# A change to a kernel

A Trainium2 kernel in raw Bass. Each change is traced through the code before it is run; then its result is given, and at the end why.

## The inputs

From the reference program:

~~~python
D_MODEL = 1024
BATCH = 1
SEQ = 256
DEPTH = 2
GRID_W = 64
CTX_LEN = 256
EPS = 1e-6
N_MOD = 6
HEAD_DIM = 64
N_Q_HEADS = 8
N_KV_HEADS = 2
Q_PER_KV = N_Q_HEADS // N_KV_HEADS
WINDOW = 128
ATTN_BLOCK = 128
BAND = 3 * ATTN_BLOCK
ROPE_BASE = 10000.0
FNET_GROUPS = 4
FNET_GROUP_DIM = 128
FNET_WIDTH = FNET_GROUPS * FNET_GROUP_DIM
HYENA_WIDTH = 512
HYENA_ORDER = 2
SHORT_CONV = 3
FILTER_EMB = 33
FILTER_BANDS = (FILTER_EMB - 1) // 2
FILTER_HIDDEN = 64
DECAY_TARGET = 1e-2
FAST_DECAY_PCT = 0.3
SLOW_DECAY_PCT = 1.5
ATTN_WIDTH = N_Q_HEADS * HEAD_DIM
KV_WIDTH = N_KV_HEADS * HEAD_DIM
N_BRANCHES = 3
Q_OFF = 0
K_OFF = Q_OFF + ATTN_WIDTH
V_OFF = K_OFF + KV_WIDTH
F_OFF = V_OFF + KV_WIDTH
H_OFF = F_OFF + FNET_WIDTH
G_OFF = H_OFF + (HYENA_ORDER + 1) * HYENA_WIDTH
IN_WIDTH = G_OFF + N_BRANCHES * D_MODEL
N_EXPERTS = 16
N_GROUPS = 4
EXPERTS_PER_GROUP = N_EXPERTS // N_GROUPS
TOP_K = 2
EXPERT_FF = 1024
EXPERT_BLOCK = 128
~~~

The reference program's inputs, by name, type and shape:

~~~text
x: float32 [1, 256, 1024]
c: float32 [1, 1024]
ctx: float32 [1, 256, 1024]
c_ctx: float32 [1024]
w_mod: float32 [2, 1024, 6144]
b_mod: float32 [2, 6144]
norm_mix: float32 [2, 1024]
norm_ffn: float32 [2, 1024]
w_in: float32 [2, 1024, 5888]
attn_sink: float32 [2, 8]
conv_w: float32 [2, 3, 1536]
conv_b: float32 [2, 1536]
filt_w1: float32 [2, 33, 64]
filt_b1: float32 [2, 64]
filt_freq: float32 [2, 64]
filt_w2: float32 [2, 64, 64]
filt_b2: float32 [2, 64]
filt_w3: float32 [2, 64, 2048]
hyena_bias: float32 [2, 2, 512]
w_branch_attn: float32 [2, 512, 1024]
w_branch_fnet: float32 [2, 512, 1024]
w_branch_hyena: float32 [2, 512, 1024]
w_out: float32 [2, 1024, 1024]
w_router: float32 [1024, 16]
b_router: float32 [16]
w_exp_gate: float32 [2, 16, 1024, 1024]
w_exp_up: float32 [2, 16, 1024, 1024]
w_exp_down: float32 [2, 16, 1024, 1024]
norm_final: float32 [1024]
~~~

## The kernel

This version passes the check below. Parts that the changes do not touch are left out, as marked.

~~~python
from contextlib import ExitStack
import concourse.bass as bass
from concourse import mybir
F32 = mybir.dt.float32
F32R = mybir.dt.float32r
I32 = mybir.dt.int32
ALU = mybir.AluOpType
ACT = mybir.ActivationFunctionType
AX = mybir.AxisListType
P = 128
D = 1024
KB = D // P
SEQ = 256
DEPTH = 2
HD = 64
NH = 8
NKV = 2
NE = 16
EPS = 1e-6
HY = 512
CH = 512
SLOT = KB * CH
HALF = SLOT // 2
N_RAW, N_SPLIT = 6, 3
N_BANK = 7
MOD_BANK = 7
UNIT = 4 * CH
PER_EXPERT = 12
PER_LAYER = PER_EXPERT * NE
W_OFF = {"q": 0, "kv": 512, "f": 768, "v": 1280, "x1": 1792, "x2": 2304, "ga": 2816, "gf": 3840, "gh": 4864}
ROWS_PER_PART = 64
OVER_BLOCKS = [3, 1]
MAGIC = 12582912.0
TWO_PI = (6.28125, 0.0019350051879882812, 3.019915981956753e-07)
INV_2PI = 0.15915494309189535
PI = 3.1415925
C_ID, C_TRI, C_ONE = 0, 128, 256
C_DFT = 384
C_INV = C_DFT + 2 * 6 * P
C_ROPE = C_INV + 4 * SEQ
C_MASK = C_ROPE + 2 * 4 * HD
C_EXP = C_MASK + 2 * 512
C_END = C_EXP + 64
FR0, FR1, FI0, FI1, FIZ, FRN = range(6)
def tokens_of(l):
    return [0, 1, 2, 3] if l < DEPTH - 1 else [0, 1]
def plan_jobs(l):
    T = tokens_of(l)
    S = list(range(len(T) // 2))
    out = []
    def job(who, *name):
        out.append((name, who))
# ... lines 53 to 103 left out
            job("dve", "mT", l, tb, half)
    for n in range(2):
        for tb in T:
            job("dve", "o", l, n, tb)
    for tb in T:
        for half in range(2):
            job("act", "hT", l, 1, tb, half)
    for tb in T:
        job("act", "r", l, tb)
    job("dve", "cnt", l)
    return out
def filter_jobs(l, g):
    taps = [[("f3", l, o, sign, tt) for sign in (1, 0) for tt in range(2)] for o in range(2)]
    spec = [[("fk", l, o, b) for b in range(5)] for o in range(2)]
    return [[("fl", l, 1)], [("fl", l, 2)], taps[0], [("fn", l, 0)], spec[0] + taps[1], [("fn", l, 1)], spec[1]][g]
GROUPS = [(l, part) for l in range(DEPTH) for part in range(3)]
SCALE_ROWS = [(2, 3), (), (0, 1)]
BIAS_LOADS = [4 + len(SCALE_ROWS[part]) for _, part in GROUPS]
UNITS_BEFORE = [0, KB, 5 * KB, 6 * KB]
RIDES = [{(br, "g", k): 1 for br in range(3) for k in range(8)}
         | {(br, "b", k): 1 for br in range(3) for k in (1, 3, 5)[:3 if br < 2 else 2]},
         {(k // 8, "g", k % 8): 1 for k in range(2, 24, 3)}]
OPENING = [("filter", 0, 0), ("unit", 0), ("unit", 1), ("filter", 0, 1), ("unit", 2), ("unit", 3), ("filter", 0, 2),
           ("filter", 0, 3), ("unit", 4), ("unit", 5), ("filter", 0, 4), ("unit", 6), ("unit", 7), ("group", 0),
           ("filter", 0, 5), ("filter", 0, 6)]
def hybrid_kernel(nc, A, out):
    jobs = []
    for kind, *what in OPENING:
        if kind == "filter":
            jobs += [(n, "dve") for n in filter_jobs(*what)]
    for l in range(DEPTH):
        for g in range(7 if l else 0):
            jobs += [(n, "dve") for n in filter_jobs(l, g)]
        jobs += plan_jobs(l)
    order = [n for n, _ in jobs]
    taker = dict(jobs)
    DONE = {n: i + 1 for i, n in enumerate(order)}
    TAKEN, seen = {}, {"act": 0, "dve": 0}
    for n in order:
        seen[taker[n]] += 1
        TAKEN[n] = seen[taker[n]]
    def w_in(l, name, n, cols):
        o = W_OFF[name] + n * CH
        return A["w_in"][l, :, o:o + cols].rearrange("(k p) n -> p k n", p=P)
    mix = []
    layer_start = []
    for l in range(DEPTH):
        layer_start.append(len(mix))
        last = tokens_of(l)[-1]
        for c in ("v", "x1", "x2", "q", "kv", "f"):
            mix.append((("in", l, c), w_in(l, c, 0, 256 if c == "kv" else CH), ("in", l, c, 3 if c == "kv" else last)))
        for br, (g, wb) in enumerate((("ga", "w_branch_attn"), ("gf", "w_branch_fnet"), ("gh", "w_branch_hyena"))):
            mix.append((("g", l, br, 0), w_in(l, g, 0, CH), ("g", l, br, 0, last)))
            mix.append((("g", l, br, 1), w_in(l, g, 1, CH), ("g", l, br, 1, last)))
# ... lines 158 to 172 left out
    SPLIT = [(key, last) for key, _, last in mix if key[0] in ("in", "g", "b", "o")]
    SPLIT_NO = {key: i for i, (key, _) in enumerate(SPLIT)}
    ctx = ExitStack()
    with ctx:
        def sb(name, shape, dt=F32):
            return ctx.enter_context(nc.sbuf_tensor(name, shape, dt))
        def sem(name):
            return ctx.enter_context(nc.semaphore(name))
        bank = [ctx.enter_context(nc.psum_tensor(f"bank{i}", [P, 512], F32)) for i in range(8)]
# ... lines 182 to 200 left out
        M = 3 * SLOT
        def lent(a, n):
            return ring[:, M + a:M + a + n]
# ... lines 204 to 231 left out
        PT = work[:, 2048:3072].rearrange("p (i k n) -> p i k n", i=2, k=4)
# ... lines 233 to 257 left out
        def parts(name, shape, at):
            return nc.alloc_sbuf_tensor_at(name, shape, F32R, offset=at)
# ... lines 260 to 275 left out
        branch_hi = parts("branch_hi", [P, 4, 512], ring_at + 4 * (M + 4096))
        branch_lo = [parts(f"branch_lo{br}", [P, 4, 512], mixed_at + 4 * at) for br, at in enumerate((3072, 5120, 0))]
        mT_lo = parts("mT_lo", [P, 4, KB, P], ring_at + 4 * M)
        c_raw = sb("c_raw", [P, 2, KB])
# ... lines 280 to 283 left out
        fcols = sb("fcols", [P, 3 * DEPTH + 1])
        fcol = fcols[:, 0:3 * DEPTH].rearrange("p (l i) -> p l i", l=DEPTH)
        side = fcols[:, 3 * DEPTH:]
        stat = sb("stat", [P, 5, 4])
# ... lines 288 to 296 left out
        most = sb("most", [P, 1], I32)
        pace = fcol[:, 0, 0:2]
        idx_beyond = c_raw[:, 0, :].rearrange("p (i t) -> p i t", i=2).bitcast(I32)
        spec_dram = nc.dram_tensor("spec_dram", (DEPTH, P, 2 * 5 * HY), F32, kind="Internal").ap()
        x_dram = nc.dram_tensor("x_dram", (P * 2, D), F32, kind="Internal").ap()
        mod_dram = nc.dram_tensor("mod_dram", (DEPTH, 2, 6, D), F32, kind="Internal").ap()
        hp_dram = nc.dram_tensor("hp_dram", (DEPTH * 2, SEQ + 2, 3 * HY), F32, kind="Internal").ap()
        ys_dram = nc.dram_tensor("ys_dram", (P * NE, D), F32, kind="Internal").ap()
        ys_over = [nc.dram_tensor(f"ys_over{l}", (P * NE * OVER_BLOCKS[l], D), F32, kind="Internal").ap()
                   for l in range(DEPTH)]
        h2_of = [nc.dram_tensor(f"h2_dram{l}", (P * len(tokens_of(l)), D), F32, kind="Internal").ap() for l in range(DEPTH)]
        row_tok_of = [nc.dram_tensor(f"row_tok{l}", (P * ROWS_PER_PART, 1), I32, kind="Internal").ap()
# ... lines 309 to 330 left out
        scaled = sem("scaled")
        var_ready = sem("var_ready")
        root_ready = sem("root_ready")
        rows_ready = sem("rows_ready")
        filt_loaded = [sem(f"filt_loaded{i}") for i in range(DEPTH)]
        taps_loaded = [sem(f"taps_loaded{i}") for i in range(DEPTH)]
        four_loaded = sem("four_loaded")
        bias_loaded = sem("bias_loaded")
        sin_in = sem("sin_in")
        spec_stored = [sem(f"spec_stored{i}") for i in range(2)]
        spec_loaded = sem("spec_loaded")
        x_loaded = sem("x_loaded")
        x_stored = sem("x_stored")
        split_hi = sem("split_hi")
        split_lo = sem("split_lo")
        split_used = sem("split_used")
        hT_high = sem("hT_high")
        mT_high = sem("mT_high")
        branch_high = sem("branch_high")
        branch_low = sem("branch_low")
        sin_out = sem("sin_out")
        abs_ready = sem("abs_ready")
        hid_ready = sem("hid_ready")
        diff_abs = sem("diff_abs")
        hp_stored = [sem(f"hp_stored{i}") for i in range(2)]
        max_ready = sem("max_ready")
        exp_done = sem("exp_done")
        sink_in = sem("sink_in")
        sink_exp = sem("sink_exp")
        ya_ready = sem("ya_ready")
        convw_loaded = [sem(f"convw_loaded{i}") for i in range(2)]
        stage_loaded = [sem(f"stage_loaded{i}") for i in range(2)]
        conv_done = sem("conv_done")
        spec_ready = sem("spec_ready")
        y_ready = sem("y_ready")
        merged_ready = sem("merged_ready")
        h2_stored = [sem(f"h2_stored{i}") for i in range(2)]
        sel_ready = sem("sel_ready")
        idx_ready = sem("idx_ready")
        scattered = sem("scattered")
        idx_loaded = sem("idx_loaded")
        xs_loaded = [sem(f"xs_loaded{i}") for i in range(2)]
        xt_mm = sem("xt_mm")
        xt_hi = sem("xt_hi")
        xt_lo = sem("xt_lo")
        hi_done = sem("hi_done")
        lo_done = sem("lo_done")
# ... lines 378 to 395 left out
        T_BEFORE = [0, 4]
        ROWS_AT = {(0, 0): 0, (0, 1): 4, (1, 0): 8, (1, 1): 12}
        N_SMALL = 16 * 4
        def group_stage(g):
            at = 2048 if g else 4608
            return mixed[:, at:at + CH], mixed[:, at + CH:at + 2 * CH]
        def unit_at(u):
            if u < KB:
                return unit_first[u], unit_loaded[u], 16
            l = 0 if u < UNITS_BEFORE[2] else 1
            b = (u - UNITS_BEFORE[l + 1]) % 3
            earlier = -(-(UNITS_BEFORE[2] - KB - b) // 3) if l else 0
            return unit_ride[b], ride_loaded[b], 16 * (earlier + (u - UNITS_BEFORE[l + 1]) // 3 + 1)
        def unit_src(u):
            l, part = GROUPS[u // KB]
            return A["w_mod"][l, :, part * UNIT:(part + 1) * UNIT].rearrange("(p k) n -> p k n", p=P)[:, u % KB, :]
        def expert_w(l, name, e, n):
            w = A[name]
            if isinstance(e, int):
                return w[l, e, :, n * CH:(n + 1) * CH].rearrange("(k p) n -> p k n", p=P)
            return w[l, bass.ds(e, 1), :, n * CH:(n + 1) * CH].rearrange("o (k p) n -> p (o k) n", p=P)
        def slot(s, cols=CH):
            return ring[:, s * SLOT:s * SLOT + KB * cols].rearrange("p (k n) -> p k n", k=KB)
        def quarter_w(l, name, e, q):
            rows = slice(2 * P * q, 2 * P * (q + 1))
            if isinstance(e, int):
                return A[name][l, e, rows, :].rearrange("(p k) n -> p (k n)", k=2)
            return A[name][l, bass.ds(e, 1), rows, :].rearrange("o (p k) n -> p (o k n)", k=2)
        def quarter(key, q):
            cols = 256 if key[0] == "in" and key[2] == "kv" else CH
            at = slot_at[key][0] * SLOT + q * 2 * cols
            return slice(at, at + 2 * cols), 2 * cols
        def raw(i):
            return ring[:, i * HALF:(i + 1) * HALF]
        EXPERT_CHUNKS = (("w_exp_gate", 0), ("w_exp_up", 0), ("w_exp_gate", 1), ("w_exp_up", 1),
                         ("w_exp_down", 0), ("w_exp_down", 1))
        EXPERT_W = ("w_exp_gate", "w_exp_up", "w_exp_down")
        def ready_at(e, p):
            if isinstance(e, int):
                p = p - 8 if e == NE else p
                return (PER_EXPERT * e - 4 if e else 0) + p + 1
            return e * PER_EXPERT + (p - 3)
        def position(e, p):
            if isinstance(e, int) and e == 0:
                return p
            return (p + 2 - (8 if isinstance(e, int) and e == NE else 0)) % N_RAW
        def turns(e):
            return 8 if isinstance(e, int) and e == 0 else PER_EXPERT
        def filter_weights(l):
            return ((w1[l], A["filt_w1"][l]), (feats[l], A["k_feats"]), (w2[l][:, 0:64], A["filt_w2"][l]),
                    (w2[l][:, 64:128], A["filt_w2"][l]))
        def tap_weights(l):
            w = A["filt_w3"][l].rearrange("h (o d n) -> d h o n", o=2, d=2)
            return ((w3[l][0:64, :, :], w[0]), (w3[l][64:128, :, :], w[1]),
                    (decay[l], A["k_decay"].rearrange("p (i n) -> p i n", i=3)[:, 0:2, :]))
        @block.sync
        def _(sp):
            owner = [None] * N_RAW
            def wait_place(i):
                if owner[i] is not None:
                    sp.wait_ge(owner[i][0], owner[i][1])
            def conv_weights(l, c):
                if c == 2:
                    sp.wait_ge(conv_done, 3 * T_BEFORE[l] + len(tokens_of(l)))
                w, loaded = conv_w[c % 2], convw_loaded[c % 2]
                sp.dma_start(w[:, 0:3, :], A["conv_w"][l, :, c * HY:(c + 1) * HY].partition_broadcast(P)).then_inc(loaded, 16)
                sp.dma_start(w[:, 3, :], A["conv_b"][l, c * HY:(c + 1) * HY].partition_broadcast(P)).then_inc(loaded, 16)
            def conv_rows(l, c, s):
                i = 3 * T_BEFORE[l] + c * len(tokens_of(l)) + 2 * s
                for b in range(2):
                    sp.wait_ge(hp_stored[b], 16 * (i // 2 + 1))
                for tt in range(2):
                    if i >= 2:
                        sp.wait_ge(conv_done, i - 1)
                    for j in range(3):
                        r = tt * P + j
                        sp.dma_start(stage[:, i % 2, j, :], hp_dram[2 * l + s, r:r + P, c * HY:(c + 1) * HY])\
                            .then_inc(stage_loaded[i % 2], 16)
                    i += 1
            for i, name in enumerate(("filt_b1", "filt_freq", "filt_b2")):
                for rows in (slice(0, 64), slice(64, P)):
                    sp.dma_start(fcol[rows, :, i], A[name].rearrange("l h -> h l")).then_inc(filt_loaded[0], 16)
            for dst, src in filter_weights(0):
                sp.dma_start(dst, src).then_inc(filt_loaded[0], 16)
            for u in range(KB):
                dst, loaded, _ = unit_at(u)
                sp.dma_start(dst, unit_src(u)).then_inc(loaded, 16)
                if u == 1:
                    for to, w in tap_weights(0):
                        sp.dma_start(to, w).then_inc(taps_loaded[0], 16)
                if u == 3:
                    sp.dma_start(const[:, :], A["k_const"]).then_inc(const_loaded, 16)
            owner[3] = (unit_used, 1)
            n = 0
            for l in range(DEPTH):
                until = layer_start[l + 1] if l + 1 < DEPTH else len(mix)
                while n < until:
                    key, src, last = mix[n]
                    s = slot_at[key][0]
                    if key[0] == "b":
                        dst = ring[:, s * SLOT:(s + 1) * SLOT].rearrange("p (k n) -> p k n", k=4)
                    else:
                        dst = slot(s, src.shape[-1])
                    k2 = src.shape[1] // 2
                    for half in range(2):
                        wait_place(2 * s + half)
                        part = slice(half * k2, (half + 1) * k2)
                        sp.dma_start(dst[:, part, :], src[:, part, :]).then_inc(slot_loaded[2 * s + half], 16)
                        owner[2 * s + half] = (mm_done, DONE[last])
# ... lines 505 to 526 left out
                def load(e, p):
                    i = position(e, p) % N_RAW
                    if isinstance(e, int) and e == 0 and p < N_RAW:
                        wait_place(i)
                        if i // 2 == 2:
                            sp.wait_ge(mm_done, DONE[("o", l, 1, tokens_of(l)[-1])])
                    else:
                        sp.wait_ge(lo_done, ready_at(e, p) + (l * PER_LAYER - N_RAW))
                    sp.dma_start(raw(i), quarter_w(l, EXPERT_W[p // 4], e if p < 8 else e - 1, p % 4))\
                        .then_inc(slot_loaded[i], 16)
                def turn(e):
                    for p in range(turns(e)):
                        load(e, p)
# ... lines 540 to 550 left out
                with sp.If(busiest > P):
                    sp.wait_ge(w_used, (l + 1) * PER_LAYER)
                    def load_all(e, done):
                        if done is not None:
                            sp.wait_ge(o["d"], done)
                        for c, (name, half) in enumerate(EXPERT_CHUNKS):
                            sp.dma_start(slot(c), expert_w(l, name, e, half)).then_inc(o["w"], 16)
                    load_all(0, None)
# ... lines 559 to 571 left out
        def _(pool):
            def rows_of(l, j):
                return mod_dram[l, :, j, :].partition_broadcast(P)
# ... lines 575 to 580 left out
            def bias_rows(g):
                l, part = GROUPS[g]
                bias, scale = group_stage(g)
                for j in range(4):
                    c = 4 * part + j
                    pool.dma_start(bias[32 * j:32 * j + 2, :], A["b_mod"][l, c * CH:(c + 1) * CH].partition_broadcast(2))\
                        .then_inc(mod_bias_loaded, 16)
                    if j in SCALE_ROWS[part]:
                        norm_g = A["norm_ffn" if part else "norm_mix"][l, (c % 2) * CH:(c % 2 + 1) * CH]
                        pool.dma_start(scale[32 * j:32 * j + 2, :], norm_g.partition_broadcast(2))\
                            .then_inc(mod_bias_loaded, 16)
            def store_group(g):
                l, part = GROUPS[g]
                pool.wait_ge(mod_made, 4 * (g + 1))
                for j in range(4):
                    c = 4 * part + j
                    pool.dma_start(mod_dram[l, :, c // 2, (c % 2) * CH:(c % 2 + 1) * CH],
                                   group_stage(g)[0][32 * j:32 * j + 2, :]).then_inc(mod_stored, 16)
            def load_unit(l, u):
                dst, loaded, _ = unit_at(u)
                if u >= UNITS_BEFORE[l + 1] + 3:
                    pool.wait_ge(unit_used, u - 2)
                pool.dma_start(dst, unit_src(u)).then_inc(loaded, 16)
# ... lines 604 to 620 left out
            def store_spectra(l):
                for o in range(2):
                    pool.wait_ge(dve_took, TAKEN[("fk", l, o, 4)])
                    pool.dma_start(spec_dram[l, :, o * 5 * HY:(o + 1) * 5 * HY],
                                   made_spectra[l][:, o, :, :].rearrange("p b n -> p (b n)")).then_inc(spec_stored[o], 16)
            store_spectra(0)
            for l in range(DEPTH):
                T = tokens_of(l)
# ... lines 629 to 668 left out
                pool.dma_start(G_bc, rows_of(l, 5)).then_inc(g_loaded, 16)
                for k, tb in enumerate(T):
                    pool.wait_ge(rows_ready, ROWS_AT[l, 1] + k + 1)
                    pool.dma_start(h2_of[l][tb * P:(tb + 1) * P, :], hrow[:, k % 2, :]).then_inc(h2_stored[k % 2], 16)
# ... lines 673 to 685 left out
                if l + 1 < DEPTH:
                    for dst, src in filter_weights(l + 1):
                        pool.dma_start(dst, src).then_inc(filt_loaded[l + 1], 16)
                    for dst, src in tap_weights(l + 1):
                        pool.dma_start(dst, src).then_inc(taps_loaded[l + 1], 16)
# ... lines 691 to 706 left out
                with pool.If(busiest > P):
# ... lines 708 to 724 left out
                    pool.wait_ge(o["pace"], 2 * m_over + 1)
                for k, tb in enumerate(T):
                    for i2, got in ((0, got_a), (1, got_b)):
                        pool.indirect_dma_start(got[:, k, :], None, ys_dram[:, :],
                                                bass.IndirectOffsetOnAxis(ap=idx_tok[:, i2, tb:tb + 1], axis=0),
                                                bounds_check=P * NE - 1, oob_is_err=False).then_inc(got_loaded[k], 16)
                with pool.If(busiest > P):
                    for k, tb in enumerate(T):
                        pool.wait_ge(got_loaded[k], 32 * (l + 1))
                        for i2, got in ((0, got_a), (1, got_b)):
                            pool.indirect_dma_start(got[:, k, :], None, ys_over[l][:, :],
                                                    bass.IndirectOffsetOnAxis(ap=idx_beyond[:, i2, tb:tb + 1], axis=0),
                                                    bounds_check=P * m_over - 1, oob_is_err=False).then_inc(o["got"], 16)
                    pool.wait_ge(o["got"], 32 * len(T))
                nc.gpsimd.tensor_tensor(pace, pace, pace, ALU.subtract).then_inc(got_ready, 1)
                pool.wait_ge(got_ready, l + 1)
                if l + 1 < DEPTH:
                    for tb in range(2):
                        pool.wait_ge(combined, tb + 1)
                        pool.dma_start(x_dram[tb * P:(tb + 1) * P, :], x[:, tb, :]).then_inc(x_stored, 16)
                    store_spectra(l + 1)
                    pool.wait_ge(x_stored, 32)
            pool.dma_start(final_w, A["norm_final"].partition_broadcast(P)).then_inc(final_loaded, 16)
            pool.wait_ge(final_loaded, 16)
        @block.scalar
        def _(act):
            took = [0]
            def take(name):
                assert taker[name] == "act" and TAKEN[name] == took[0] + 1, name
                took[0] += 1
                act.wait_ge(mm_done, DONE[name])
                return bank[(DONE[name] - 1) % N_BANK]
            act.dma_start(c_raw[:, 0, :], A["c"].rearrange("o (p k) -> p (o k)", p=P)).then_inc(c_loaded, 16)
            act.dma_start(c_raw[:, 1, :], A["c_ctx"].rearrange("(p k) -> p k", p=P)).then_inc(c_loaded, 16)
            act.wait_ge(c_loaded, 32)
            nc.scalar.activation(c_act[:, :, :], c_raw[:, :, :].rearrange("p s k -> p k s"), ACT.Silu).then_inc(c_ready, 1)
            SQUARES = [0, 4, 8, 12, 14]
            def squares(ph, tbs, ready):
                for k, tb in enumerate(tbs):
                    ready(k)
                    dump = [hexp.rearrange("p i n -> p (i n)")] if ph == 2 else [hrow[:, i, :] for i in range(2)]
                    if k >= len(dump):
                        act.wait_ge(squared, SQUARES[ph] + k + 1 - len(dump))
                    nc.scalar.activation(dump[k % len(dump)], x[:, tb, :], ACT.Square,
                                         accum_out=stat[:, 0, k:k + 1]).then_inc(squared, 1)
            def root(ph, nt):
                act.wait_ge(var_ready, ph + 1)
                nc.scalar.activation(stat[:, 2, 0:nt], stat[:, 1, 0:nt], ACT.Sqrt).then_inc(root_ready, 1)
            def split_high(key):
                c = SPLIT_NO[key]
                s, v = slot_at[key]
                for q in range(4):
                    act.wait_ge(slot_loaded[2 * s + q // 2], v)
                    if c == 0:
                        act.wait_ge(unit_used, KB)
                    else:
                        if q < 3:
                            act.wait_ge(split_used, 3 * (c - 1) + q + 1)
# ... lines 783 to 787 left out
            def high_parts(l, tb, half, name, out_sem):
                act.wait_ge(mm_done, DONE[name])
                b = bank[(DONE[name] - 1) % N_BANK]
                nc.scalar.activation(hT_hi[:, 4 * half:4 * half + 4, tb * P:(tb + 1) * P],
                                     b[:, :].rearrange("p (k n) -> p k n", k=4), ACT.Copy).then_inc(out_sem, 1)
            def transposed(l, ph, tbs):
                for tb in tbs:
                    for half in range(2):
                        b = take(("hT", l, ph, tb, half))
                        nc.scalar.activation(hT[:, 4 * half:4 * half + 4, tb * P:(tb + 1) * P],
                                             b[:, :].rearrange("p (k n) -> p k n", k=4), ACT.Copy)\
                            .then_inc(act_took, 1)
            def filter_step(l, g):
                if g < 2:
                    rows = slice(0, 64 if g == 0 else P)
                    act.wait_ge(sin_in, 2 * l + g + 1)
                    nc.scalar.activation(hid[rows, 2 + g, :], hid[rows, 0, :], ACT.Sin).then_inc(sin_out, 1)
                if g in (2, 4):
                    o = g // 4
                    for tt in range(2):
                        act.wait_ge(dve_took, TAKEN[("f3", l, o, 1, tt)])
                        if o:
                            act.wait_ge(mm_done, DONE[("fn", l, 0)])
                        nc.scalar.activation(filt_abs[l][:, tt, :], filt_pm[l][:, 1, tt, :], ACT.Abs).then_inc(diff_abs, 1)
            for kind, *what in OPENING:
                if kind == "filter":
                    filter_step(*what)
                    if what == [0, 4]:
# ... lines 816 to 820 left out
            for l in range(DEPTH):
                T = tokens_of(l)
# ... lines 823 to 830 left out
                if l == 0:
                    act.wait_ge(spec_stored[0], 16)
                for c, name in enumerate(("v", "x1", "x2")):
                    ahead = split_high(("in", l, ("x1", "x2", "q")[c]))
                    for _ in range(3):
                        next(ahead)
                    for k, tb in enumerate(T):
                        if k == len(T) // 2:
                            next(ahead)
# ... lines 840 to 854 left out
                act.wait_ge(conv_done, 3 * T_BEFORE[l] + 2 * len(T))
                for k, tb in enumerate(T):
                    if k == len(T) // 2:
                        next(ahead)
# ... lines 859 to 960 left out
                def take_xs(e, par):
                    for half in range(2):
                        act.wait_ge(xt_mm, e * 2 + (2 * Lb + half + 1))
                        nc.scalar.activation(xsT_hi[:, par, 4 * half:4 * half + 4, :],
                                             bank[2 + half][:, :].rearrange("p (k n) -> p k n", k=4), ACT.Copy)\
                            .then_inc(xt_hi, 1)
                def gate(e):
                    act.wait_ge(w_used, ready_at(e, 3) + Wb)
                    if not (isinstance(e, int) and e + Lb == 0):
                        act.wait_ge(h_done, e * 2 + 2 * Lb)
                    for n in range(2):
                        nc.scalar.activation(silu[:, n, :], bank[2 + 2 * n][:, :], ACT.Silu).then_inc(silu_done, 1)
# ... lines 973 to 988 left out
                def high_next(e, p):
                    if isinstance(e, int) and e == NE - 1:
                        high(NE, 8 + p)
                    else:
                        high(e + 1, p)
# ... lines 994 to 1032 left out
                act.wait_ge(got_ready, l + 1)
                for k, tb in enumerate(T):
                    act.wait_ge(got_loaded[k], 32 * (l + 1))
                    nc.scalar.activation(got_a[:, k, :], got_a[:, k, :], ACT.Copy, scale=w_tok[:, 0, k:k + 1])\
# ... lines 1037 to 1040 left out
        def _(dve):
            steps = [0]
            took = [0]
            def link(ins):
                steps[0] += 1
                ins.then_inc(dve_step, 1)
                dve.wait_ge(dve_step, steps[0])
            def take(name):
                assert taker[name] == "dve" and TAKEN[name] == took[0] + 1, name
                took[0] += 1
                dve.wait_ge(mm_done, DONE[name])
                return bank[(DONE[name] - 1) % N_BANK]
            def TT(o, a, b, op):
                return nc.vector.tensor_tensor(o, a, b, op)
            def modulation(g):
                part = GROUPS[g][1]
                rows, scale = group_stage(g)
                dve.wait_ge(unit_used, KB * (g + 1))
                dve.wait_ge(mod_bias_loaded, 16 * sum(BIAS_LOADS[:g + 1]))
                for j in range(4):
                    at = slice(32 * j, 32 * j + 2)
                    ins = TT(rows[at, :], bank[MOD_BANK][at, :], rows[at, :], ALU.add)
                    if j in SCALE_ROWS[part]:
                        link(ins)
                        ins = nc.vector.scalar_tensor_tensor(out=rows[at, :], in0=rows[at, :], scalar=1.0,
                                                             in1=scale[at, :], op0=ALU.add, op1=ALU.mult)
                    ins.then_inc(mod_made, 1)
            def hidden_layer(l, n):
                rows = slice(0, 64 if n == 0 else P)
                b = take(("fl", l, n + 1))
                h0, h1 = hid[rows, 0, :], hid[rows, 1, :]
                if n == 0:
                    dve.wait_ge(filt_loaded[0], 160)
                    if l:
                        dve.wait_ge(filt_loaded[l], 64)
                nc.vector.tensor_scalar(h0, b[rows, 0:SEQ], fcol[rows, l, 2 * n:2 * n + 1], fcol[rows, l, 1:2],
                                        ALU.add, ALU.mult).then_inc(dve_took, 1)
                dve.wait_ge(dve_took, took[0])
                link(nc.vector.tensor_scalar(h1, h0, INV_2PI, MAGIC, ALU.mult, ALU.add))
                link(nc.vector.tensor_scalar(h1, h1, -MAGIC, None, ALU.add))
                for part in TWO_PI:
                    link(nc.vector.scalar_tensor_tensor(out=h0, in0=h1, scalar=-part, in1=h0, op0=ALU.mult,
                                                        op1=ALU.add))
                nc.vector.tensor_scalar(h0, h0, PI, -PI, ALU.min, ALU.max).then_inc(sin_in, 1)
                dve.wait_ge(sin_out, 2 * l + n + 1)
                if n:
                    link(nc.vector.memset(hid[64:P, 3, 0:1], 0.0))
                    nc.vector.tensor_scalar(hid[:, 2, :], hid[:, 3, :], side, None, ALU.mult).then_inc(hid_ready, 1)
            def taps(l, o):
                if o:
                    dve.wait_ge(mm_done, DONE[("fk", l, 0, 4)])
                else:
                    dve.wait_ge(taps_loaded[l], 48)
                for sign in (1, 0):
                    for tt in range(2):
                        b = take(("f3", l, o, sign, tt))
                        TT(filt_pm[l][:, sign, tt, :], b[:, :], decay[l][:, tt, :], ALU.mult).then_inc(dve_took, 1)
                        dve.wait_ge(dve_took, took[0])
# ... lines 1099 to 1104 left out
            def tap_norm(l, o):
                b = take(("fn", l, o))
                nc.vector.reciprocal(rnorm[l], b[:, :]).then_inc(dve_took, 1)
                dve.wait_ge(dve_took, took[0])
            def tap_spectra(l, o):
                for k in range(5):
                    b = take(("fk", l, o, k))
                    TT(made_spectra[l][:, o, k, :], b[:, :], rnorm[l], ALU.mult).then_inc(dve_took, 1)
                    dve.wait_ge(dve_took, took[0])
            def filter_step(l, g):
                if g < 2:
                    hidden_layer(l, g)
                elif g == 2:
                    taps(l, 0)
                elif g in (3, 5):
                    tap_norm(l, g // 4)
                elif g == 4:
                    tap_spectra(l, 0)
                    taps(l, 1)
                else:
                    tap_spectra(l, 1)
            def inverse_rms(ph, tbs):
                nt = len(tbs)
                dve.wait_ge(squared, [4, 8, 12, 14, 16][ph])
                nc.vector.tensor_scalar(stat[:, 1, 0:nt], stat[:, 0, 0:nt], 1.0 / D, EPS, ALU.mult, ALU.add)\
                    .then_inc(var_ready, 1)
                dve.wait_ge(root_ready, ph + 1)
                link(nc.vector.reciprocal(stat[:, 3, 0:nt], stat[:, 2, 0:nt]))
                link(TT(stat[:, 4, 0:nt], stat[:, 3, 0:nt], stat[:, 3, 0:nt], ALU.mult))
                link(TT(stat[:, 4, 0:nt], stat[:, 4, 0:nt], stat[:, 1, 0:nt], ALU.mult))
                link(nc.vector.tensor_scalar(stat[:, 4, 0:nt], stat[:, 4, 0:nt], -0.5, 1.5, ALU.mult, ALU.add))
                link(TT(stat[:, 3, 0:nt], stat[:, 3, 0:nt], stat[:, 4, 0:nt], ALU.mult))
            def split_low(key):
                for q in range(4):
                    dve.wait_ge(split_hi, 4 * SPLIT_NO[key] + q + 1)
                    cols, n = quarter(key, q)
                    TT(m_lo[:, cols], ring[:, cols], m_hi[:, q, 0:n].bitcast(F32), ALU.subtract).then_inc(split_lo, 1)
                    yield
            link(nc.vector.memset(side[0:64, :], 1.0))
            link(nc.vector.memset(side[64:P, :], -1.0))
            for kind, *what in OPENING:
                if kind == "filter":
                    filter_step(*what)
                elif kind == "group":
                    modulation(*what)
            dve.wait_ge(small_loaded, N_SMALL)
            def low_parts(l, tb, half, name, lo, in_sem, v):
                b = take(name)
                dve.wait_ge(in_sem, v)
                TT(lo[:, tb, 4 * half:4 * half + 4, :], b[:, :].rearrange("p (k n) -> p k n", k=4),
                   hT_hi[:, 4 * half:4 * half + 4, tb * P:(tb + 1) * P].bitcast(F32), ALU.subtract).then_inc(dve_took, 1)
            def low_rows(l, tb):
                if l and tb < 2:
                    dve.wait_ge(x_stored, 16 * (tb + 1))
                for half in range(2):
                    low_parts(l, tb, half, ("hT", l, 0, tb, half), hT_lo, hT_high, 8 * l + 2 * tb + half + 1)
            def norm(l, p, tbs):
                ph = 2 * l + p
                inverse_rms(ph, tbs)
                dve.wait_ge(ab_loaded, 32 * (ph + 1))
                for k, tb in enumerate(tbs):
                    if k >= 2:
                        dve.wait_ge(mm_done, DONE[("hT", l, p, tbs[k - 2], 1)])
# ... lines 1168 to 1199 left out
            for l in range(DEPTH):
                T = tokens_of(l)
# ... lines 1202 to 1236 left out
                low = split_low(("in", l, "f"))
                for k, tb in enumerate(T):
                    b = take(("in", l, "q", tb))
                    if k == 0:
# ... lines 1241 to 1266 left out
                def finish_block(tb, i):
                    n = T_BEFORE[l] + i
                    dve.wait_ge(sink_exp, n + 1)
                    dve.wait_ge(exp_done, NH * (n + 1))
                    link(TT(att[:, i % 2, 5, :], att[:, i % 2, 2, :], att[:, i % 2, 4, :], ALU.add))
                    link(nc.vector.reciprocal(att[:, i % 2, 5, :], att[:, i % 2, 5, :]))
                    dve.wait_ge(dve_took, took[0])
                    y3 = ya[:, i % 2, :].rearrange("p (h d) -> p h d", h=NH)
                    TT(y3, y3, att[:, i % 2, 5, :].unsqueeze(2).broadcast_to([P, NH, HD]), ALU.mult).then_inc(ya_ready, 1)
# ... lines 1276 to 1333 left out
                for br in range(3):
                    for q, _ in enumerate(split_low(("g", l, br, 1))):
                        if (l, br, q) == (0, 2, 1):
                            modulation(3)
                    w = nt * P
                    dve.wait_ge(branch_high, 3 * l + br + 1)
                    TT(branch_lo[br][:, :, 0:w], branch_T[br][:, :, 0:w], branch_hi[:, :, 0:w].bitcast(F32),
                       ALU.subtract).then_inc(branch_low, 1)
                    for q, _ in enumerate(split_low(("b", l, br))):
                        if (l, br, q) == (0, 1, 0):
                            modulation(2)
# ... lines 1345 to 1392 left out
                def r(i):
                    return rt[:, i, 0:w16]
                def r4(i):
                    return r(i).rearrange("p (q i) -> p q i", i=4)
                def r16(i):
                    return r(i).rearrange("p (t e) -> p t e", e=NE)
                def beats(val, res, k):
                    for j in range(4):
                        if j < 3:
                            link(TT(res[j][:, :, j + 1:4], val[:, :, j:j + 1].broadcast_to([P, k, 3 - j]),
                                    val[:, :, j + 1:4], ALU.is_ge))
                        if j > 0:
                            link(TT(res[j][:, :, 0:j], val[:, :, j:j + 1].broadcast_to([P, k, j]), val[:, :, 0:j],
                                    ALU.is_gt))
# ... lines 1407 to 1417 left out
                def q4(i):
                    return rt4[:, i, 0:nt * 4].rearrange("p (t g) -> p t g", g=4)
# ... lines 1420 to 1468 left out
                def low(e, p):
                    pos = position(e, p)
                    dve.wait_ge(hi_done, ready_at(e, p) + Wb)
                    TT(w_lo[:, pos % N_SPLIT, :], raw(pos % N_RAW), w_hi[:, pos % N_SPLIT, :].bitcast(F32),
                       ALU.subtract).then_inc(lo_done, 1)
                def low_next(e, p):
                    if isinstance(e, int) and e == NE - 1:
                        low(NE, 8 + p)
                    else:
                        low(e + 1, p)
                def take_ys(e, par):
                    dve.wait_ge(w_used, ready_at(e + 1, 11) + Wb)
                    if not (isinstance(e, int) and e < 2):
                        dve.wait_ge(ys_stored[par], (e - par) * 8 + 8 * Lb)
                    for n in range(2):
                        nc.vector.tensor_copy(ys[:, par, n * CH:(n + 1) * CH], bank[n][:, :]).then_inc(ys_took, 1)
                def hidden(e):
                    dve.wait_ge(silu_done, e * 2 + (2 * Lb + 2))
                    dve.wait_ge(w_used, ready_at(e, 7) + Wb)
                    if not (isinstance(e, int) and e + Lb == 0):
                        dve.wait_ge(ht_mm, e * 2 + 2 * Lb)
                    for n in range(2):
                        TT(hexp[:, n, :], bank[3 + 2 * n][:, :], silu[:, n, :], ALU.mult).then_inc(h_done, 1)
                def low_of(bk, hi, lo, half, par, made, out_sem, v):
                    dve.wait_ge(made, v)
                    part = slice(4 * half, 4 * half + 4)
                    TT(lo[:, par, part, :], bk[:, :].rearrange("p (k n) -> p k n", k=4),
                       hi[:, par, part, :].bitcast(F32), ALU.subtract).then_inc(out_sem, 1)
                def low_xs(e, par):
                    for half in range(2):
                        low_of(bank[2 + half], xsT_hi, xsT_lo, half, par, xt_hi, xt_lo, e * 2 + (2 * Lb + half + 1))
# ... lines 1500 to 1550 left out
                dve.wait_ge(got_ready, l + 1)
                for k, tb in enumerate(T):
                    dve.wait_ge(got_loaded[k], 32 * (l + 1))
                    dve.wait_ge(scaled, T_BEFORE[l] + k + 1)
# ... lines 1555 to 1568 left out
        def _(pe):
            at = [0]
            def begin(*name):
                i = at[0]
                assert order[i] == name, (order[i], name)
                if i >= N_BANK:
                    old = order[i - N_BANK]
                    pe.wait_ge(act_took if taker[old] == "act" else dve_took, TAKEN[old])
                at[0] += 1
                return bank[i % N_BANK]
            def mm(o, a, b, first, last):
                return nc.tensor.matmul(o, a, b, start=first, stop=last)
            def turn(dst, src, n):
                for j in range(n):
                    ins = nc.tensor.transpose(dst[:, j * P:(j + 1) * P], src[:, j * P:(j + 1) * P], ident)
                return ins
            unit = [0]
            def modulation():
                u = unit[0]
                unit[0] += 1
                g, k = u // KB, u % KB
                src, loaded, v = unit_at(u)
# ... lines 1591 to 1600 left out
            def ride(l, br, kind, at):
                if (br, kind, at) in RIDES[l]:
                    modulation()
            def taps(l, o):
                pe.wait_ge(hid_ready, l + 1)
                pe.wait_ge(taps_loaded[l], 48)
                for sign in (1, 0):
                    for tt in range(2):
                        b = begin("f3", l, o, sign, tt)
                        mm(b[:, :], hid[:, 3 - sign, tt * P:(tt + 1) * P], w3[l][:, o, :], True, True).then_inc(mm_done, 1)
            def tap_norm(l, o):
                pe.wait_ge(abs_ready, 4 * l + 2 * o + 2)
                b = begin("fn", l, o)
                for tt in range(2):
                    ins = mm(b[:, :], ones, filt_abs[l][:, tt, :], tt == 0, tt == 1)
                ins.then_inc(mm_done, 1)
            def tap_spectra(l, o):
                for k, (blk, sign) in enumerate(((FR0, 0), (FR1, 0), (FIZ, 1), (FI1, 1), (FRN, 0))):
                    b = begin("fk", l, o, k)
                    for tt in range(2):
                        ins = mm(b[:, :], dft[:, tt, blk, :], filt_pm[l][:, sign, tt, :], tt == 0, tt == 1)
                    ins.then_inc(mm_done, 1)
            def filter_step(l, g):
                if g == 0:
                    pe.wait_ge(filt_loaded[l], 64 if l else 160)
                    b = begin("fl", l, 1)
                    mm(b[0:64, 0:SEQ], w1[l], feats[l], True, True).then_inc(mm_done, 1)
                elif g == 1:
                    pe.wait_ge(sin_out, 2 * l + 1)
                    b = begin("fl", l, 2)
                    mm(b[:, 0:SEQ], w2[l], hid[0:64, 2, :], True, True).then_inc(mm_done, 1)
                elif g == 2:
                    taps(l, 0)
                elif g in (3, 5):
                    if l == 0 and g == 3:
                        pe.wait_ge(const_loaded, 16)
                    tap_norm(l, g // 4)
                elif g == 4:
                    tap_spectra(l, 0)
                    taps(l, 1)
                else:
                    tap_spectra(l, 1)
            for kind, *what in OPENING:
                if kind == "unit":
                    modulation()
                elif kind == "filter":
                    filter_step(*what)
            pe.wait_ge(small_loaded, N_SMALL)
            for l in range(DEPTH):
                T = tokens_of(l)
                nt = len(T)
                Lb = NE * l
                def turn_rows(p, tbs):
                    for k, tb in enumerate(tbs):
                        pe.wait_ge(rows_ready, ROWS_AT[l, p] + k + 1)
                        for half in range(2):
                            b = begin("hT", l, p, tb, half)
                            turn(b, hrow[:, k % 2, half * 512:(half + 1) * 512], 4).then_inc(mm_done, 1)
# ... lines 1659 to 1725 left out
                def turn_ya(k):
                    pe.wait_ge(ya_ready, T_BEFORE[l] + k + 1)
                    b = begin("yaT", l, T[k])
                    turn(b, ya[:, k % 2, :], 4).then_inc(mm_done, 1)
                for i in range(len(heads) + 3):
                    if i < len(heads):
                        tb, h = heads[i]
                        g, j = h // 4, h % 4
                        keys = slice(0, 512) if tb < 2 else slice(256, 512)
                        b = begin("sc", l, tb, h)
                        mm(b[:, 0:keys.stop - keys.start], qT[g * HD:(g + 1) * HD, j, tb * P:(tb + 1) * P],
# ... lines 1737 to 1742 left out
                    if i >= 3:
# ... lines 1744 to 1747 left out
                        b = begin("pv", l, tb, h)
                        for n, k in enumerate(kb):
                            ins = mm(b[:, 0:HD], PT[:, (i - 3) % 2, n, :], vrow[:, k, g * HD:(g + 1) * HD], n == 0,
                                     n == len(kb) - 1)
# ... lines 1752 to 1756 left out
                for o in range(2):
# ... lines 1758 to 1765 left out
                    for s in range(nt // 2):
                        pe.wait_ge(spec_ready, 2 * T_BEFORE[l] + 2 * (o * (nt // 2) + s + 1))
                        for tt in range(2):
# ... lines 1769 to 1771 left out
                            ins.then_inc(mm_done, 1)
                for k, tb in enumerate(T):
                    pe.wait_ge(y_ready, 2 * T_BEFORE[l] + nt + k + 1)
                    b = begin("yhT", l, tb)
                    turn(b, z[:, tb, 0, :], 4).then_inc(mm_done, 1)
                pe.wait_ge(act_took, TAKEN[("yhT", l, T[-1])])
                for br in range(3):
# ... lines 1779 to 1781 left out
                    for n in range(2):
                        banks = [begin("b", l, br, n, tb) for tb in T]
                        for q in range(4):
# ... lines 1785 to 1797 left out
                            ride(l, br, "b", 4 * n + q)
                for k, tb in enumerate(T):
                    pe.wait_ge(merged_ready, 2 * T_BEFORE[l] + nt + k + 1)
                    for half in range(2):
# ... lines 1802 to 1826 left out
                def turn_xs(e, par):
                    if isinstance(e, int):
                        pe.wait_ge(xs_loaded[par], 8 * Lb + 16 * (e // 2 + 1))
                    else:
                        pe.wait_ge(xs_loaded[par], (e - par) * 8 + (8 * Lb + 16))
                    if not (isinstance(e, int) and e == 0):
                        pe.wait_ge(h_done, e * 2 + 2 * Lb)
                    for half in range(2):
                        turn_rows_of(bank[2 + half], xs[:, par, half * 512:(half + 1) * 512]).then_inc(xt_mm, 1)
                def turn_rows_of(dst, src):
                    s4 = src.rearrange("p (q i k) -> p q k i", q=2, k=2)
                    for j in range(4):
                        ins = nc.tensor.transpose(dst[:, j * P:(j + 1) * P], s4[:, j // 2, j % 2, :], ident)
                    return ins
                def product(bk, hi, lo, e, p, par):
                    pe.wait_ge(lo_done, ready_at(e, p) + Wb)
                    i = position(e, p) % N_SPLIT
                    for k in range(2):
                        kk = 2 * (p % 4) + k
                        first = p % 4 == 0 and k == 0
                        for n in range(2):
                            cols = slice(k * D + n * CH, k * D + (n + 1) * CH)
                            mm(bk[n][:, :], hi[:, par, kk, :], w_hi[:, i, cols], first, False)
                            mm(bk[n][:, :], hi[:, par, kk, :], w_lo[:, i, cols], False, False)
                        for n in range(2):
                            cols = slice(k * D + n * CH, k * D + (n + 1) * CH)
                            ins = mm(bk[n][:, :], lo[:, par, kk, :], w_hi[:, i, cols], False, p % 4 == 3 and k == 1)
                    ins.then_inc(w_used, 1)
                def gate_up(e, par):
                    pe.wait_ge(xt_lo, e * 2 + (2 * Lb + 2))
                    for p in range(8):
                        up = p // 4
                        product((bank[2 + up], bank[4 + up]), xsT_hi, xsT_lo, e, p, par)
                def down(e, par, part):
                    pe.wait_ge(ht_lo, e * 2 + (2 * Lb + 2))
                    if not (isinstance(e, int) and e + Lb == 0):
                        pe.wait_ge(ys_took, e * 2 + 2 * Lb)
                    for p in (8 + 2 * part, 9 + 2 * part):
                        product((bank[0], bank[1]), hexpT_hi, hexpT_lo, e + 1, p, par)
                def turn_h(e):
                    for half in range(2):
                        pe.wait_ge(h_done, e * 2 + (2 * Lb + half + 1))
                        if not (isinstance(e, int) and e == 0):
                            pe.wait_ge(ht_lo, e * 2 + (2 * Lb - 2 + half + 1))
                        turn_rows_of(bank[6 + half], hexp[:, half, :]).then_inc(ht_mm, 1)
# ... lines 1872 to 1875 left out
                def expert(e, par, last=False):
                    gate_up(e, par)
                    down(e - 1, 1 - par, 0)
                    turn_h(e)
                    if not last:
                        turn_xs(e + 1, 1 - par)
                    down(e - 1, 1 - par, 1)
# ... lines 1883 to 1919 left out
_INS = ['x', 'c', 'ctx', 'c_ctx', 'w_mod', 'b_mod', 'norm_mix', 'norm_ffn', 'w_in', 'attn_sink', 'conv_w', 'conv_b',
        'filt_w1', 'filt_b1', 'filt_freq', 'filt_w2', 'filt_b2', 'filt_w3', 'hyena_bias', 'w_branch_attn',
        'w_branch_fnet', 'w_branch_hyena', 'w_out', 'w_router', 'b_router', 'w_exp_gate', 'w_exp_up', 'w_exp_down',
        'norm_final']
def _constants():
# ... lines 1925 to 1953 left out
    for half, pos in ((0, t // 64), (1, t % 64)):
        a = (pos.astype(f32)[:, None] * freqs).astype(f32).astype(np.float64)
        c = slice(32 * half, 32 * half + 32)
        rope[:, 2, c] = np.concatenate([np.cos(a), np.cos(a)], 1)
        rope[:, 3, c] = np.concatenate([-np.sin(a), np.sin(a)], 1)
# ... lines 1959 to 1963 left out
    const[:, C_EXP:C_END] = np.tile(np.arange(16), 4)[None]
# ... lines 1965 to 1985 left out
def kernel(**inputs):
# ... lines 1987 to 1992 left out
    for name in _INS:
        a = _np.ascontiguousarray(inputs[name])
        arrays[f"in_{name}_dram"] = a
        aps[name] = nc.dram_tensor(f"in_{name}_dram", a.shape, _mybir.dt.from_np(a.dtype), kind="ExternalInput").ap()
    for name, a in _constants().items():
        arrays[f"in_{name}_dram"] = a
        aps[name] = nc.dram_tensor(f"in_{name}_dram", a.shape, _mybir.dt.from_np(a.dtype), kind="ExternalInput").ap()
    out = nc.dram_tensor("out_0_dram", (1, SEQ, D), _mybir.dt.float32, kind="ExternalOutput").ap()
# ... lines 2001 to 2004 left out
~~~

## The check

Each version is built for the chip and then run in the instruction-level simulator with its race detector on. The run must end, and the outputs must be finite and agree with the reference within bounds. A version can fail by a data race, a semaphore race, a deadlock, NaN or inf, wrong values, a read of memory that it has not written, or a refusal by the build. The simulator fills memory that was never written with NaN and refuses most reads of bytes that still belong to an earlier tile.

## Change 1, to the kernel above

~~~diff
--- before.py
+++ after.py
@@ -124,7 +124,7 @@
          | {(br, "b", k): 1 for br in range(3) for k in (1, 3, 5)[:3 if br < 2 else 2]},
          {(k // 8, "g", k % 8): 1 for k in range(2, 24, 3)}]
 OPENING = [("filter", 0, 0), ("unit", 0), ("unit", 1), ("filter", 0, 1), ("unit", 2), ("unit", 3), ("filter", 0, 2),
-           ("filter", 0, 3), ("unit", 4), ("unit", 5), ("filter", 0, 4), ("unit", 6), ("unit", 7), ("group", 0),
+           ("filter", 0, 3), ("unit", 4), ("unit", 5), ("unit", 6), ("unit", 7), ("group", 0), ("filter", 0, 4),
            ("filter", 0, 5), ("filter", 0, 6)]
 def hybrid_kernel(nc, A, out):
     jobs = []
@@ -351,6 +351,7 @@
         sin_out = sem("sin_out")
         abs_ready = sem("abs_ready")
         hid_ready = sem("hid_ready")
+        fcol_loaded = sem("fcol_loaded")
         diff_abs = sem("diff_abs")
         hp_stored = [sem(f"hp_stored{i}") for i in range(2)]
         max_ready = sem("max_ready")
@@ -472,9 +473,6 @@
                         sp.dma_start(stage[:, i % 2, j, :], hp_dram[2 * l + s, r:r + P, c * HY:(c + 1) * HY])\
                             .then_inc(stage_loaded[i % 2], 16)
                     i += 1
-            for i, name in enumerate(("filt_b1", "filt_freq", "filt_b2")):
-                for rows in (slice(0, 64), slice(64, P)):
-                    sp.dma_start(fcol[rows, :, i], A[name].rearrange("l h -> h l")).then_inc(filt_loaded[0], 16)
             for dst, src in filter_weights(0):
                 sp.dma_start(dst, src).then_inc(filt_loaded[0], 16)
             for u in range(KB):
@@ -756,6 +754,9 @@
                 return bank[(DONE[name] - 1) % N_BANK]
             act.dma_start(c_raw[:, 0, :], A["c"].rearrange("o (p k) -> p (o k)", p=P)).then_inc(c_loaded, 16)
             act.dma_start(c_raw[:, 1, :], A["c_ctx"].rearrange("(p k) -> p k", p=P)).then_inc(c_loaded, 16)
+            for i, name in enumerate(("filt_b1", "filt_freq", "filt_b2")):
+                for rows in (slice(0, 64), slice(64, P))[:2 if i else 1]:
+                    act.dma_start(fcol[rows, :, i], A[name].rearrange("l h -> h l")).then_inc(fcol_loaded, 16)
             act.wait_ge(c_loaded, 32)
             nc.scalar.activation(c_act[:, :, :], c_raw[:, :, :].rearrange("p s k -> p k s"), ACT.Silu).then_inc(c_ready, 1)
             SQUARES = [0, 4, 8, 12, 14]
@@ -1070,9 +1071,7 @@
                 b = take(("fl", l, n + 1))
                 h0, h1 = hid[rows, 0, :], hid[rows, 1, :]
                 if n == 0:
-                    dve.wait_ge(filt_loaded[0], 160)
-                    if l:
-                        dve.wait_ge(filt_loaded[l], 64)
+                    dve.wait_ge(fcol_loaded, 80)
                 nc.vector.tensor_scalar(h0, b[rows, 0:SEQ], fcol[rows, l, 2 * n:2 * n + 1], fcol[rows, l, 1:2],
                                         ALU.add, ALU.mult).then_inc(dve_took, 1)
                 dve.wait_ge(dve_took, took[0])
@@ -1622,7 +1621,7 @@
                     ins.then_inc(mm_done, 1)
             def filter_step(l, g):
                 if g == 0:
-                    pe.wait_ge(filt_loaded[l], 64 if l else 160)
+                    pe.wait_ge(filt_loaded[l], 64)
                     b = begin("fl", l, 1)
                     mm(b[0:64, 0:SEQ], w1[l], feats[l], True, True).then_inc(mm_done, 1)
                 elif g == 1:
~~~

### Trace

1. Hunks in order.
 - `OPENING`: `("filter", 0, 4)` moves behind units 6 and 7 and `("group", 0)`. It touches the order on PE and DVE, MOD_BANK 7 and `unit_used`.
 - A new semaphore `fcol_loaded`.
 - SP loses six DMAs into `fcol`, each adding 16 to `filt_loaded[0]`.
 - ACT gains DMAs into `fcol`, with the row list cut by `[:2 if i else 1]`, each adding 16 to `fcol_loaded`.
 - DVE `hidden_layer`: the waits on `filt_loaded` become `dve.wait_ge(fcol_loaded, 80)`.
 - PE `filter_step`: the wait becomes `filt_loaded[l], 64` for both layers.

2. Job order. `jobs` takes only the filter entries of `OPENING`. They still run (0,0), (0,1), up to (0,6), so `order`, `DONE`, `TAKEN` and the bank numbers do not change. The `assert order[i] == name` in `begin` stays satisfied.

3. Can the new opening deadlock? PE now runs filter 3, units 4 to 7, then filter 4. DVE runs `tap_norm(0,0)`, then `modulation(0)`, which waits `unit_used >= 8` and `mod_bias_loaded >= 16*BIAS_LOADS[0] = 96`. Units 4 to 7 load on SP through `unit_loaded`. In the printed SP code that loop waits on nothing. PE needs no DVE result from filter 4 for the units, as they use bank 7, outside `N_BANK`. Some lines of PE `modulation` are left out. The group 0 bias loads are issued by Pool in a partly left out stretch, and the printed `store_spectra(0)` follows that stretch. DVE then reaches `tap_spectra(0,0)`, whose banks PE fills after the units. No cycle shows in the printed lines.

4. Does ACT depend on the moved entry? For (0,4) it waits `dve_took` at `("f3",0,1,1,tt)` and `mm_done` at `("fn",0,0)`. Both are reached after group 0, and ACT supplies nothing the units need beyond `c_ready`, which it raises earlier. The lines under `if what == [0, 4]` are left out. `split_high` waits `unit_used >= KB`, which is now reached before filter 4, but ACT is in program order behind its own filter steps. That part closes; left out buffer aliases cannot be judged.

5. PE count. `filter_weights(0)` lists four DMAs, 4*16 = 64. Those are now the only increments of `filt_loaded[0]`; before, six more made 160. A wait for 64 is the full total, so no partial DMA can satisfy it. For layer 1, Pool issues four, again 64.

6. The DVE wait that went. In layer 1 `hidden_layer` no longer waits `filt_loaded[1]`. DVE reads the PE bank and `fcol`, not `w1` or `feats`. Its `take` waits `mm_done` of a matmul that PE issued after waiting for 64. That closes it.

7. ACT DMA count. i=0 gives `[:1]`, only rows 0:64. i=1 gives two and i=2 gives two. Total 5, so 5*16 = 80, the exact full total. A shared semaphore is sound at its full total: the Trainium skill, on why a DMA increments its semaphore by 16, states that only the full count means the data landed. ACT is an HWDGE issuer, plain fp32 copies are legal there, and the destination is SBUF.

8. Which bytes of `fcol` are now written? `fcol` is [P, 2, 3], and each DMA fills both layers of column i.
 - i=0 (b1): partitions 0 to 63.
 - i=1 (freq): 0 to 127.
 - i=2 (b2): 0 to 127.
 Partitions 64 to 127 of column 0 are no longer loaded. The `side` memsets cover only column 6 of `fcols`.

9. Does the filter read the missing half? n=0 has `rows = slice(0, 64)`, reading `fcol[0:64, l, 0:1]` and `fcol[0:64, l, 1:2]`: written. n=1 has rows 0:128, reading `fcol[rows, l, 2:3]` and `fcol[rows, l, 1:2]`: written. The same holds for layer 1. The filter arithmetic closes.

10. Does anything else name those bytes? `pace = fcol[:, 0, 0:2]` covers all 128 partitions, layer 0, columns 0 and 1. Pool executes, once per layer,
 `nc.gpsimd.tensor_tensor(pace, pace, pace, ALU.subtract).then_inc(got_ready, 1)`.
 It reads `pace` twice as input. On partition 100 the elements are `fcol[100,0,0]` and `fcol[100,0,1]`. The second was loaded by the freq DMA. The first was formerly loaded by the `slice(64, P)` DMA of `filt_b1`, which the new slice drops. So 64 partitions feed an element that no printed instruction writes.

11. Might another instruction write it first? Parts of Pool's stream and of the overflow branch are left out, and `o["pace"]` suggests another operation of this kind there, inside `pool.If(busiest > P)`. No printed line puts a memset or other producer on that element before the subtraction; the b1 load was its visible writer. If a left out pace operation subtracts as well, it meets the same unwritten element sooner.

12. What follows from the read? The memory holds the NaN fill, and NaN minus NaN is NaN, so the subtraction does not clean it. Partitions 64 to 127 of that column are read by no filter step: layer 1 uses `fcol[rows, 1, ...]`, a different index. The outputs would therefore stay finite, and the fault lies in the read itself, reached at the end of layer 0 when Pool signals `got_ready`.

13. Ordering of the new writers against `pace`: ACT's DMAs end before DVE passes `fcol_loaded >= 80`. Pool's `store_spectra(0)` waits `dve_took` at `("fk",0,o,4)`, which lies after that wait in DVE order. The loaded part is thus ordered before Pool's write. No race arises there.

14. Weighing. The reordering and both new counts (64 and 80) hold on the printed lines. The narrowed b1 load fits its filter use, but `pace` aliases the same column over all partitions, and Pool reads it whatever the schedule or routing. The first failure expected is a read of never-written SBUF by the `pace` subtraction in layer 0. The remaining doubt is whether a left out line initialises `pace`, and whether the simulator reports the fill as a NaN instead.

Verdict before the run: it reads memory that it has not written, or goes out of bounds (chance of passing: 10 in 100).

### Result

The version read memory that it had not written, or went out of bounds.

~~~text
RuntimeError: Attempt to read data for sbuf tensor fcols (id: 32) accessed memory that's partially uninitialized
~~~

## Trying a fix

Step 10 found this fault, with the missing half from step 8. The message's `fcols` is the tensor behind `fcol` and `pace`, and "partially uninitialized" fits column 0 of partitions 64 to 127. The repair restores that `filt_b1` load on ACT: six DMAs, so 6*16 = 96.

~~~diff
--- before.py
+++ after.py
@@ -756,5 +756,5 @@
             act.dma_start(c_raw[:, 1, :], A["c_ctx"].rearrange("(p k) -> p k", p=P)).then_inc(c_loaded, 16)
             for i, name in enumerate(("filt_b1", "filt_freq", "filt_b2")):
-                for rows in (slice(0, 64), slice(64, P))[:2 if i else 1]:
+                for rows in (slice(0, 64), slice(64, P)):
                     act.dma_start(fcol[rows, :, i], A[name].rearrange("l h -> h l")).then_inc(fcol_loaded, 16)
             act.wait_ge(c_loaded, 32)
@@ -1072,5 +1072,5 @@
                 h0, h1 = hid[rows, 0, :], hid[rows, 1, :]
                 if n == 0:
-                    dve.wait_ge(fcol_loaded, 80)
+                    dve.wait_ge(fcol_loaded, 96)
                 nc.vector.tensor_scalar(h0, b[rows, 0:SEQ], fcol[rows, l, 2 * n:2 * n + 1], fcol[rows, l, 1:2],
                                         ALU.add, ALU.mult).then_inc(dve_took, 1)
~~~

All 128 partitions of columns 0 to 2 are loaded again, so `pace` has a producer for every element it reads. The full count of six loads is 96, which DVE awaits before the work that Pool's `store_spectra(0)` follows, so the new load is ordered before the Pool write. The opening order and the 64 counts stay. What remains is a race or wrong values from a left-out alias that the failed read hid; that weighs little. Chance of passing: 90 in 100.

The patched version passed the check.

The run confirms that six loads with a wait for 96 pass together with the new opening order; neither edited line was tested alone, and nothing was run on a chip. The patch cures the fault by giving each element of `pace` a writer. It gives up one part of the change, the `filt_b1` load narrowed to partitions 0 to 63.

## Why change 1 failed

The deciding rule comes from the check: a `tensor_tensor` input in SBUF that was never written is refused, whatever becomes of the value. Before the change the six loads on SP wrote every element of `pace`, waited for together with the four filter weight loads as 10 × 16 = 160.

On a chip the subtraction would work on leftover bits, and no printed line uses its value: it serves to raise `got_ready`. Only the checker objects, as far as the printed code shows (not run).

The trace in hindsight. The verdict before the run was right. Steps 8 and 10 decided it. Step 4 is false in "Both are reached after group 0": `("fn", 0, 0)` belongs to filter (0,3), which PE issues before unit 4, so only the `("f3", 0, 1, 1, tt)` waits come after the group. The doubt left in step 14 is settled: nothing initialises all of the bytes before the read, and the check reports an uninitialised read, not a NaN. Steps 3, 4 and 11 rested partly on left-out lines. The patched version, which keeps the new opening order, settles for the simulator that this order does not deadlock.

To carry over. When a load is narrowed to the rows its main consumer reads, look up every alias of the buffer, including dummy operands used only for pacing or to raise a semaphore, and check that each byte they read still has a writer.
